# A change to a kernel

A Trainium2 kernel in raw Bass. Each change is traced through the code before it is run; then its result is given, and at the end why.

## The inputs

From the reference program:

~~~python
D_MODEL = 1024
BATCH = 1
SEQ = 256
DEPTH = 1
DEC_BATCH = 1
DEC_SEQ = 1024
PAST_LEN = 512
GRID_W = 64
HEAD_DIM = 128
N_HEADS = D_MODEL // HEAD_DIM
N_KV_HEADS = N_HEADS // 4
Q_BLOCK = 128
ROPE_THETA = 10000.0
ATTN_W = N_HEADS * HEAD_DIM
KV_W = N_KV_HEADS * HEAD_DIM
POOL_WINDOWS = (2, 4, 8, 16)
POOL_GROUPS = len(POOL_WINDOWS)
POOL_W = D_MODEL // 2
POOL_GC = POOL_W // POOL_GROUPS
IN_W = ATTN_W + 2 * KV_W + POOL_W + 2 * D_MODEL
N_EXP_GROUPS = 4
EXP_PER_GROUP = 4
N_EXPERTS = N_EXP_GROUPS * EXP_PER_GROUP
TOP_K = 2
D_EXPERT = 256
EPS = 1e-6
kernel_name = "hybrid_diffusion_prefix_gqa_pool_hiermoe_step"
_drawn_inputs = setup_inputs
def setup_inputs(seed: int = 0) -> dict:
    key = jax.random.key(seed)
    ks = jax.random.split(key, 26)
    f32 = jnp.float32
    nrm = lambda k, shape, s: jax.random.normal(k, shape, f32) * s
    return {
        'x_prompt': nrm(ks[0], (BATCH, SEQ, D_MODEL), 1.0),
        'x_sample': nrm(ks[1], (DEC_BATCH, DEC_SEQ, D_MODEL), 1.0),
        'cache_k': nrm(ks[2], (DEC_BATCH, DEPTH, PAST_LEN, N_KV_HEADS, HEAD_DIM), 1.0),
        'cache_v': nrm(ks[3], (DEC_BATCH, DEPTH, PAST_LEN, N_KV_HEADS, HEAD_DIM), 1.0),
        'c': nrm(ks[4], (DEC_BATCH, D_MODEL), 1.0),
        'c_ctx': nrm(ks[5], (D_MODEL,), 1.0),
        'norm1_g': 1.0 + nrm(ks[6], (DEPTH, D_MODEL), 0.02),
        'norm2_g': 1.0 + nrm(ks[7], (DEPTH, D_MODEL), 0.02),
        'w_ada': nrm(ks[8], (DEPTH, D_MODEL, 6 * D_MODEL), 0.5 * D_MODEL ** -0.5),
        'b_ada': nrm(ks[9], (DEPTH, 6 * D_MODEL), 0.02),
        'w_in': nrm(ks[10], (DEPTH, D_MODEL, IN_W), D_MODEL ** -0.5),
        'q_norm_g': 1.0 + nrm(ks[11], (DEPTH, HEAD_DIM), 0.02),
        'k_norm_g': 1.0 + nrm(ks[12], (DEPTH, HEAD_DIM), 0.02),
        'w_pool': nrm(ks[13], (DEPTH, POOL_GROUPS, POOL_GC, POOL_GC), POOL_GC ** -0.5),
        'pool_scale': 1.0 + nrm(ks[14], (DEPTH, POOL_W), 0.02),
        'w_branch_a': nrm(ks[15], (DEPTH, ATTN_W, D_MODEL), ATTN_W ** -0.5),
        'w_branch_b': nrm(ks[16], (DEPTH, POOL_W, D_MODEL), POOL_W ** -0.5),
        'w_out': nrm(ks[17], (DEPTH, D_MODEL, D_MODEL), D_MODEL ** -0.5),
        'w_router_group': nrm(ks[18], (DEPTH, D_MODEL, N_EXP_GROUPS), D_MODEL ** -0.5),
        'w_router_expert': nrm(ks[19], (DEPTH, D_MODEL, N_EXPERTS), D_MODEL ** -0.5),
        'w_exp_gate': nrm(ks[20], (DEPTH, N_EXPERTS, D_MODEL, D_EXPERT), D_MODEL ** -0.5),
        'w_exp_up': nrm(ks[21], (DEPTH, N_EXPERTS, D_MODEL, D_EXPERT), D_MODEL ** -0.5),
        'w_exp_down': nrm(ks[22], (DEPTH, N_EXPERTS, D_EXPERT, D_MODEL), D_EXPERT ** -0.5),
        'final_norm_g': 1.0 + nrm(ks[23], (D_MODEL,), 0.02),
    }
def setup_inputs(seed=0):
    import zlib
    import numpy as np
    out = dict(_drawn_inputs(seed))
    spreads = {}
    factors = {'cache_k': 8.0,
     'cache_v': 8.0,
     'norm1_g': 2.887,
     'norm2_g': 5.567,
     'q_norm_g': 8.0,
     'k_norm_g': 3.092,
     'pool_scale': 8.0,
     'final_norm_g': 2.902}
    for name, (base, spread) in spreads.items():
        noise = np.random.default_rng([zlib.crc32(name.encode()), seed]).standard_normal(out[name].shape)
        drawn = base * np.exp(spread * noise) if base else spread * noise
        out[name] = __import__('jax').numpy.asarray(drawn.astype(out[name].dtype))
    for name, factor in factors.items():
        out[name] = (out[name] * factor).astype(out[name].dtype)
    return out
~~~

## The kernel

This version passes the check below. Parts that the changes do not touch are left out, as marked.

~~~python
from collections import namedtuple
from contextlib import ExitStack
import numpy as np
import concourse.bass as bass
from concourse import mybir
ALU = mybir.AluOpType
ACT = mybir.ActivationFunctionType
AX = mybir.AxisListType
F32 = mybir.dt.float32
F32R = mybir.dt.float32r
I32 = mybir.dt.int32
P = 128
D = 1024
CTX, LAT, PAST = 256, 1024, 512
TOK = CTX + LAT
TILES = TOK // P
CTX_TILES = CTX // P
KC = D // P
HEADS, KV, HD = 8, 2, 128
GRP = HEADS // KV
KEYS = TOK + PAST
KEY_TILES = KEYS // P
LAT_KEYS = LAT + PAST
EG, EPG, NE, FE = 4, 4, 16, 256
# ... lines 25 to 27 left out
PAIR = 2 * P
QUAD = 32
N_ADA = 6 * D // PAIR
GROUPS = [(0, 512), (512, 512), (1024, 256)]
# ... lines 32 to 35 left out
HALF = TILES // 2
# ... lines 37 to 43 left out
        self.eng, self.sem, self.n, self.extra = eng, sem, 0, 0
    def step(self, ins):
        ins.then_inc(self.sem, 1)
        self.n += 1
        self.eng.wait_ge(self.sem, self.extra + self.n)
    def enter(self, i, per):
        self.start, self.per, self.extra = self.n, per, i * per
# ... lines 51 to 53 left out
def build(nc, io, last_block=99):
    with ExitStack() as ctx:
        base = (nc.sbuf_base + 31) // 32 * 32
        def at(name, shape, dt, off):
            return nc.alloc_sbuf_tensor_at(name, shape, dt, offset=base + off)
        early = []
        passed = nc.alloc_semaphore("passed")
        def sem(name):
            early.append(nc.alloc_semaphore(name))
            return early[-1]
        KB = 1024
        RA, RHL, RKV, RW, RS, RC = 0, 40 * KB, 120 * KB, 176 * KB, 200 * KB, 205 * KB
        psum = ctx.enter_context(nc.psum_tensor("psum", [P, 4096], F32))
# ... lines 67 to 71 left out
        ident = small("ident", [P, P])
# ... lines 73 to 91 left out
        h_hi = at("h_hi", [P, KC, TOK], F32R, RHL)
        h_lo = at("h_lo", [P, KC, TOK], F32R, RHL + 40 * KB)
        xt = at("xt", [P, TILES, D], F32, RA)
        xnT = at("xnT", [P, KC, TOK], F32, RKV)
        ada = [at(f"ada{j}", [P, KC, PAIR], F32, RKV + (40 + 8 * j) * KB) for j in range(2)]
# ... lines 97 to 104 stand in the diff
        sq_junk = at("sq_junk", [P, D], F32, RHL)
# ... lines 106 to 112 left out
        qT = at("qT", [P, HEADS, TOK], F32, RA)
# ... lines 114 to 118 left out
        kT_hi = at("kT_hi", [P, KV, KEYS], F32R, RKV)
# ... lines 120 to 132 stand in the diff
        XP_PAIRS, GATE_PAIRS, Q_PAIRS = 2, 8, 4
        G0, Q0, K0, V0 = 2, 10, 14, 15
        N_PAIRS = 16
        def pass_wait(pool):
            pool.sem_inc(passed, 1)
        par_sets = (0, 1536)
        AUX = (3072, 3584)
# ... lines 140 to 149 stand in the diff
                sp.dma_start(cc[:], io["cvec"]).then_inc(s["c_in"], 16)
# ... lines 151 to 204 left out
                load_w(V0)
# ... lines 206 to 220 stand in the diff
            @block.tensor
            def _(pe):
# ... lines 223 to 324 left out
                def sums(n, j):
                    pe.wait_ge(s[f"sq_r{j}"], n + 1)
                    for t in range(TILES):
                        a = par_sets[j] + TOK + t
                        mm = pe.matmul(psum[:, a:a + 96], sq[j][:, t * P:(t + 1) * P], ones[:, 0:96], start=True, stop=True)
                    mm.then_inc(s["ss_mm"], 1)
                def spread(n, j):
                    pe.wait_ge(s["rt_r"], 2 * n + j + 1)
                    pe.wait_ge(s["rs_out"], 2 * (2 * n + j))
                    for t in range(TILES):
                        a = par_sets[j] + TOK + t * P if t < CTX_TILES else AUX[0] + (t - CTX_TILES) * P
                        mm = pe.transpose(psum[:, a:a + P], rt[:, t:t + 1].broadcast_to([P, P]), ident[:])
                    mm.then_inc(s["rs_mm"], 1)
                def hooks(n, j):
                    return {2: lambda: sums(n, j), 5: lambda: spread(n, j)}
                with pe.Fori(0, Q_PAIRS) as i:
# ... lines 341 to 360 stand in the diff
                    act.wait_ge(s["xT_ps"], t + 1)
# ... lines 362 to 380 left out
                def split(n, j):
                    act.wait_ge(s["w_in0"], 16 * (n + 1))
                    act.wait_ge(s[f"mm{j}"], n)
                    nc.scalar.copy(w_hi[j][:], w_raw[:, :, j * P:(j + 1) * P]).then_inc(s[f"w_hi{j}"], 1)
# ... lines 385 to 442 left out
                    root(4, j)
# ... lines 444 to 461 stand in the diff
            def _(pool):
                def split(n, j):
                    pool.wait_ge(s[f"w_hi{j}"], n + 1)
                    nc.gpsimd.tensor_tensor(w_lo[j][:], w_raw[:, :, j * P:(j + 1) * P], w_hi[j][:], ALU.subtract).then_inc(s[f"w_lo{j}"], 1)
# ... lines 466 to 479 left out
                for j in range(2):
# ... lines 481 to 489 stand in the diff
            def _(dve):
# ... lines 491 to 638 left out
                with dve.Fori(0, Q_PAIRS) as i:
                    own.enter(i, 24)
                    for j in range(2):
# ... lines 642 to 644 left out
                        dve.sem_inc(s["q_fin"], 1)
                    own.leave(Q_PAIRS)
# ... lines 647 to 673 stand in the diff
        H_LO_POOL = (3, 7)
# ... lines 675 to 680 left out
        SCALE = HD ** -0.5
# ... lines 682 to 687 stand in the diff
            qt = u - 8 * kv
# ... lines 689 to 696 stand in the diff
            return 4 * x.u + g
        def banks_scored(x, g):
# ... lines 699 to 706 stand in the diff
                    after(x, g)
                    if g < GRP - 1:
                        head(x, g + 1)
                if n is not None:
# ... lines 711 to 726 stand in the diff
                        own.enter(i, per)
# ... lines 728 to 730 left out
                    if own:
# ... lines 732 to 748 stand in the diff
                sp.wait_ge(s["a_fill"], 16 * (TILES + 2))
            @block.tensor
            def _(pe):
                def head(x, g):
# ... lines 753 to 771 left out
                def block_(x, g):
# ... lines 773 to 783 left out
                def tail(x):
                    for c in range(x.keys // P)[-3:]:
# ... lines 786 to 793 stand in the diff
                        pe.matmul(o, sq_hi[:, g, :], kT_lo[:, x.kv, 0:CTX], start=False, stop=False)
                        mm = pe.matmul(o, sq_lo[:, g, :], kT_hi[:, x.kv, 0:CTX], start=False, stop=True)
# ... lines 796 to 803 stand in the diff
                        mm.then_inc(s["c_turned"], 1)
                def short_value(z):
                    x = short[z]
                    pe.wait_ge(s["c_pv_out"], z)
                    for c, copied in enumerate(("c_out_a", "c_out_d")):
# ... lines 809 to 815 stand in the diff
                    act.wait_ge(s["a_neg_max"], 4 * x.u + g + 1)
                    if g == 0 and (not isinstance(x.u, int) or x.u > 1):
                        for b in range(3):
                            act.wait_ge(s[f"a_turned{b}"], 4 * x.u - 4)
                    nc.scalar.activation(prob[x.par][:, g, 0:x.keys], psum[:, SC:SC + x.keys], ACT.Exp, bias=nmax[:, x.par, g:g + 1],
                                         scale=SCALE, accum_out=esum[:, x.par, g:g + 1]).then_inc(s["a_exped"], 1)
                def block_(x, g):
# ... lines 823 to 827 left out
                def tail(x):
# ... lines 829 to 831 left out
                def short_score(z):
# ... lines 833 to 837 left out
                def short_turn(z):
                    act.wait_ge(s["c_turned"], 2 * z + 1)
                    nc.scalar.copy(sprobT[0][:], psum[:, TC[0]:TC[0] + 512]).then_inc(s["c_out_a"], 1)
                def short_value(z):
                    x = short[z]
# ... lines 843 to 849 stand in the diff
                    if not isinstance(x.u, int) or x.u > 1:
# ... lines 851 to 856 left out
                    nc.gpsimd.tensor_tensor(q_lo[x.par][:], q, q_hi[x.par][:], ALU.subtract).then_inc(s["a_q_lo_r"], 1)
                def head(x, g):
# ... lines 859 to 878 stand in the diff
                def head(x, g):
                    for b in range(3):
                        dve.wait_ge(s["a_scored"], banks_scored(x, g) + b + 1)
                        ins = nc.vector.reduce_max(rmax[:, b:b + 1], psum[:, SC + 512 * b:SC + 512 * (b + 1)], AX.X)
                    own.step(ins)
                    own.step(nc.vector.reduce_max(rmax[:, 3:4], rmax[:, 0:3], AX.X))
                    nc.vector.tensor_scalar(nmax[:, x.par, g:g + 1], rmax[:, 3:4], -SCALE, None, ALU.mult).then_inc(s["a_neg_max"], 1)
                def block_(x, g):
# ... lines 887 to 889 left out
                def after(x, g):
# ... lines 891 to 894 left out
                def short_score(z):
# ... lines 896 to 899 left out
                def short_norm(z):
                    dve.wait_ge(s["c_exped"], GRP * (z + 1))
                    dve.wait_ge(s["c_normed"], z)
                    own.step(nc.vector.reciprocal(short_inv[:], short_sum[:]))
                    nc.vector.tensor_tensor(sprob[:], sprob[:], short_inv[:].unsqueeze(2).broadcast_to([P, GRP, CTX]), ALU.mult).then_inc(s["c_normed"], 1)
# ... lines 905 to 911 stand in the diff
            @block.sync
# ... lines 913 to 939 stand in the diff
                    else:
# ... lines 941 to 945 left out
            def _(pe):
                def product(o, w_h, w_l, j, a_hi, a_lo, k0, k1, sem_, ready=None, hooks={}):
# ... lines 948 to 956 left out
                    mm.then_inc(sem_, 1)
# ... lines 958 to 973 stand in the diff
                    branches(i + 1, 0)
                    branches(i + 1, 1)
                def merged_ready(k):
# ... lines 977 to 987 left out
                def out(n, j, ready=None, hooks={}):
                    pe.wait_ge(s[f"m_wo_hi{j}"], n + 1)
# ... lines 990 to 998 stand in the diff
                    out(i + 1, 1, hooks={3: lambda: turn(i + 1, 0)})
                turn(3, 1)
            @block.scalar
# ... lines 1002 to 1015 stand in the diff
                def split_wo(n, j):
# ... lines 1017 to 1023 stand in the diff
                for k in range(KC):
                    act.wait_ge(s["m_merged"], k + 1)
                    nc.scalar.copy(h_hi[:, k, :], merged[:, k, :]).then_inc(s["m_mg_hi"], 1)
                def out(n, j, more=True):
                    act.wait_ge(s[f"m_mmO{j}"], n + 1)
                    for q, (g, w) in enumerate(STREAMS):
                        nc.scalar.mul(ost[j][:, g:g + w], psum[:, par_sets[j] + g:par_sets[j] + g + w],
                                      gate1[:, 2 * j + q:2 * j + q + 1]).then_inc(s[f"m_ost_r{j}"], 1)
                    if more:
                        split_wo(n + 1, j)
# ... lines 1034 to 1048 left out
            def _(pool):
                def split_wm(n, j):
                    pool.wait_ge(s[f"m_wm_hi{j}"], n + 1)
                    nc.gpsimd.tensor_tensor(wm_lo[j][:], wm_raw[:, :, j * P:(j + 1) * P], wm_hi[j][:], ALU.subtract).then_inc(s[f"m_wm_lo{j}"], 1)
# ... lines 1053 to 1059 stand in the diff
                def split_wo(n, j):
                    pool.wait_ge(s[f"m_wo_hi{j}"], n + 1)
                    nc.gpsimd.tensor_tensor(wo_lo[j][:], wo_raw[:, :, j * P:(j + 1) * P], wo_hi[j][:], ALU.subtract).then_inc(s[f"m_wo_lo{j}"], 1)
# ... lines 1063 to 1071 left out
            def _(dve):
                own = Tally(dve, s["m_dve_c"])
                for k in range(KC):
# ... lines 1075 to 1095 stand in the diff
                for k in range(KC):
                    if k not in H_LO_POOL:
                        dve.wait_ge(s["m_mg_hi"], k + 1)
                        nc.vector.tensor_tensor(h_lo[:, k, :], merged[:, k, :], h_hi[:, k, :], ALU.subtract).then_inc(s["m_mg_lo_d"], 1)
                dve.wait_ge(s["m_x_in"], 16)
                with dve.Fori(0, 4) as i:
                    for j in range(2):
                        for q, (g, w) in enumerate(GROUPS):
                            dve.wait_ge(s["m_o_turn"], 6 * i + 3 * j + q + 1)
                            bank = AUX[(3 * j + q) % 2]
                            v = x1[:, g // P:(g + w) // P, bass.ds((2 * i + j) * P, P)]
# ... lines 1107 to 1112 stand in the diff
        route = at("route", [P, ROUTE_W], F32, RHL + 72 * KB)
        r_at = [RKV + 48 * KB]
        def routed(name, shape, dt=F32):
# ... lines 1116 to 1134 left out
        sums = routed("sums", [P, NE, NE])
# ... lines 1136 to 1287 left out
                nc.gpsimd.tensor_copy(before_r[:], tabs["before"]).then_inc(s["r_tabs"], 1)
# ... lines 1289 to 1812 left out
def kernel(**inputs):
# ... lines 1814 to 1817 left out
    arrays = layouts({name: _np.asarray(a) for name, a in inputs.items()})
# ... lines 1819 to 1829 stand in the diff
~~~

## The check

Each version is built for the chip and then run in the instruction-level simulator with its race detector on. The run must end, and the outputs must be finite and agree with the reference within bounds. A version can fail by a data race, a semaphore race, a deadlock, NaN or inf, wrong values, a read of memory that it has not written, or a refusal by the build. The simulator fills memory that was never written with NaN and refuses most reads of bytes that still belong to an earlier tile.

## Change 1, to the kernel above

~~~diff
--- before.py
+++ after.py
@@ -97,8 +97,10 @@
         ada_raw = [at(f"ada_raw{j}", [P, KC, PAIR], F32, RHL + o * KB) for j, o in enumerate((20, 60, 30, 70))]
         ada_first_buf = ada + ada_raw + ada
         w_raw = at("w_raw", [P, KC, PAIR], F32, RW)
-        w_hi = [at(f"w_hi{j}", [P, KC, P], F32R, RW + (8 + 8 * j) * KB) for j in range(2)]
-        w_lo = [at(f"w_lo{j}", [P, KC, P], F32R, RW + (12 + 8 * j) * KB) for j in range(2)]
+        w_hi = [at(f"w_hi{j}", [P, KC, P], F32R, RW + (8 + 4 * j) * KB) for j in range(2)]
+        w_lo = [at(f"w_lo{j}", [P, KC, P], F32R, RW + (16 + 4 * j) * KB) for j in range(2)]
+        v_hi = at("v_hi", [P, 2, KC, P], F32R, RW + 8 * KB)
+        v_lo = at("v_lo", [P, 2, KC, P], F32R, RW + 16 * KB)
         stage = at("stage", [P, TOK], F32, RS)
         cs32 = at("cs32", [P, KC, QUAD], F32, RS)
         sel = at("sel", [P, QUAD], F32, RS + KB)
@@ -120,13 +122,14 @@
         kT_lo = at("kT_lo", [P, KV, KEYS], F32R, RKV + 14 * KB)
         vals = at("vals", [P, KEY_TILES, KV * HD], F32, RKV + 28 * KB)
         kraw = [stage, at("kraw1", [P, TOK], F32, RKV + 40 * KB)]
-        vraw = [stage, at("vraw1", [P, TOK], F32, RHL)]
+        sq_hi = at("sq_hi", [P, GRP, P], F32R, RW)
+        sq_lo = at("sq_lo", [P, GRP, P], F32R, RW + 2 * KB)
         kc_raw = at("kc_raw", [P, KV, PAST], F32, RHL + 8 * KB)
         s = {}
         for n in ("eps_r x_ss rs_used consts rope wpool_in icnt_in x_sq x_scaled xT_ps xT_outa xT_outd c_in c_sig c_silu fa_mm fa_rows fa_turn fa_mods ada_mm0 ada_mm1 ada_rows0 ada_rows1 ada_turn mods_r0 mods_r1 ada_in0 ada_in1 "
                   "mods_b h_raw h_hi_r h_lo_r w_in0 w_hi0 w_hi1 w_lo0 w_lo1 mm0 mm1 ps_free0 ps_free1 pad0 xp_in xp_used "
                   "d_done gate_r0 gate_r1 gate_st0 gate_st1 py_ps py_out py_st sq_r0 sq_r1 ss_mm rt_sq rt_r rs_mm rs_out q_raw q_sin q_cos q_fin "
-                  "k_fin k_hi k_lo kout v_raw vout v_ps v_out_a v_out_d cache_in cache_hi cache_lo dve_c").split():
+                  "k_fin k_hi k_lo kout vout v_mm v_out_a v_out_d cache_in cache_hi cache_lo sq_first dve_c").split():
             s[n] = sem("b1_" + n)
         x_in = [sem(f"x_in{t}") for t in range(TILES)]
         ada_first = [sem(f"ada_first{b}") for b in range(8)]
@@ -140,10 +143,8 @@
         ROWS_AT = AUX[0]
         FIRST = (0, 4, 1, 5, 2, 6, 3, 7)
         X_BUFS = 4
-        def v_chunk(n):
-            j, (g, w) = n // 3, GROUPS[n % 3]
-            return (vals[:, g // P:(g + w) // P, j * HD:(j + 1) * HD],
-                    psum[:, AUX[n % 2]:AUX[n % 2] + w].rearrange("p (t d) -> p t d", d=P))
+        def v_pair(p):
+            return vals[:, 2 * p:2 * p + 2, :].rearrange("p t n -> p (t n)"), psum[:, 512 * p:512 * (p + 1)]
         with nc.Block() as block:
             @block.sync
             def _(sp):
@@ -206,15 +207,14 @@
                 for j in range(2):
                     sp.wait_ge(s["q_raw"], HEADS + j + 1)
                     sp.dma_start(io["out_k"][j], kraw[j][:, 0:CTX]).then_inc(s["kout"], 16)
-                for j in range(2):
-                    sp.wait_ge(s["v_raw"], j + 1)
-                    if j == 1:
-                        sp.dma_start(kc_raw[:], io["cache_k"]).then_inc(s["cache_in"], 16)
-                        sp.wait_ge(s["k_fin"], 2)
-                        sp.dma_start(vals[:, TILES:KEY_TILES, :], io["cache_v"]).then_inc(s["cache_in"], 16)
-                    sp.dma_start(io["out_v"][j], vraw[j][:, 0:CTX]).then_inc(s["vout"], 16)
                 sp.wait_ge(s["kout"], 32)
-                sp.wait_ge(s["vout"], 32)
+                sp.wait_ge(s["k_lo"], 2)
+                sp.dma_start(vals[:, TILES:KEY_TILES, :], io["cache_v"]).then_inc(s["cache_in"], 16)
+                sp.wait_ge(s["v_out_a"], 1)
+                sp.dma_start(io["out_v"].rearrange("(t p) n -> p t n", p=P), vals[:, 0:CTX_TILES, :]).then_inc(s["vout"], 16)
+                sp.wait_ge(s["v_mm"], TILES)
+                sp.dma_start(kc_raw[:], io["cache_k"]).then_inc(s["cache_in"], 16)
+                sp.wait_ge(s["vout"], 16)
                 for j in range(2):
                     sp.wait_ge(s[f"gate_st{j}"], 16 * GATE_PAIRS)
                 sp.wait_ge(s["cache_in"], 32)
@@ -341,20 +341,26 @@
                     project(i + Q0, 1, hooks=hooks(i, 0))
                     project(i + Q0 + 1, 0, hooks=hooks(i, 1))
                 project(K0, 1, hooks=hooks(4, 0))
-                project(V0, 0, hooks=hooks(4, 1))
-                project(V0, 1)
+                def v_tile(t):
+                    o = psum[:, t * KV * HD:(t + 1) * KV * HD]
+                    h = slice(t * P, (t + 1) * P)
+                    for k in range(KC):
+                        pe.matmul(o, h_hi[:, k, h], v_hi[:, :, k, :], start=(k == 0), stop=False)
+                        pe.matmul(o, h_hi[:, k, h], v_lo[:, :, k, :], start=False, stop=False)
+                        mm = pe.matmul(o, h_lo[:, k, h], v_hi[:, :, k, :], start=False, stop=(k == KC - 1))
+                    mm.then_inc(s["v_mm"], 1)
                 for j in range(2):
-                    pe.wait_ge(s["v_raw"], j + 1)
-                    for q, (g, w) in enumerate(GROUPS):
-                        n = 3 * j + q
-                        if n == 0:
-                            pe.wait_ge(s["rs_out"], 20)
-                        if n >= 2:
-                            pe.wait_ge(s["v_out_d" if n % 2 else "v_out_a"], n // 2)
-                        for r in range(w // P):
-                            mm = pe.transpose(psum[:, AUX[n % 2] + r * P:AUX[n % 2] + (r + 1) * P],
-                                              vraw[j][:, g + r * P:g + (r + 1) * P], ident[:])
-                        mm.then_inc(s["v_ps"], 1)
+                    pe.wait_ge(s[f"w_hi{j}"], V0 + 1)
+                    pe.wait_ge(s[f"w_lo{j}"], V0 + 1)
+                pe.wait_ge(s["ps_free0"], V0)
+                for t in range(TILES):
+                    if t == 6:
+                        pe.wait_ge(s["ps_free1"], V0)
+                    v_tile(t)
+                    if t == 1:
+                        sums(4, 1)
+                    if t == 3:
+                        spread(4, 1)
             @block.scalar
             def _(act):
                 def act_out(t):
@@ -444,18 +450,11 @@
                 for j in range(2):
                     act.wait_ge(s["k_fin"], j + 1)
                     nc.scalar.copy(kT_hi[:, j, 0:TOK], kraw[j][:]).then_inc(s["k_hi"], 1)
-                act.wait_ge(s["k_lo"], 2)
-                act.wait_ge(s["kout"], 32)
-                for j in range(2):
-                    act.wait_ge(s[f"mm{j}"], V0 + 1)
-                    if j == 1:
-                        act.wait_ge(s["mm1"], V0 + 1)
-                    nc.scalar.copy(vraw[j][:], psum[:, par_sets[j]:par_sets[j] + TOK]).then_inc(s["v_raw"], 1)
                 act.wait_ge(s["q_fin"], HEADS)
                 act.wait_ge(s["k_fin"], 2)
-                for n in range(0, 6, 2):
-                    act.wait_ge(s["v_ps"], n + 1)
-                    nc.scalar.copy(*v_chunk(n)).then_inc(s["v_out_a"], 1)
+                for p in range(0, HALF, 2):
+                    act.wait_ge(s["v_mm"], 2 * p + 2)
+                    nc.scalar.copy(*v_pair(p)).then_inc(s["v_out_a"], 1)
                 act.wait_ge(s["cache_in"], 32)
                 nc.scalar.copy(kT_hi[:, :, TOK:KEYS], kc_raw[:]).then_inc(s["cache_hi"], 1)
             @block.gpsimd
@@ -481,9 +480,14 @@
                     split(V0, j)
                     pool.wait_ge(s["q_sin"], HEADS + j + 1)
                     nc.gpsimd.tensor_tensor(kraw[j][:, CTX:TOK], kraw[j][:, CTX:TOK], cos[:], ALU.mult).then_inc(s["q_cos"], 1)
+                pool.wait_ge(s["q_fin"], HEADS)
                 for j in range(2):
                     pool.wait_ge(s["k_hi"], j + 1)
                     nc.gpsimd.tensor_tensor(kT_lo[:, j, 0:TOK], kraw[j][:], kT_hi[:, j, 0:TOK], ALU.subtract).then_inc(s["k_lo"], 1)
+                pool.wait_ge(s["w_lo1"], N_PAIRS)
+                nc.gpsimd.tensor_copy(sq_hi[:], qT[:, 0:GRP, 0:P]).then_inc(s["sq_first"], 1)
+                pool.wait_ge(s["sq_first"], 1)
+                nc.gpsimd.tensor_tensor(sq_lo[:], qT[:, 0:GRP, 0:P], sq_hi[:], ALU.subtract).then_inc(s["sq_first"], 1)
                 pool.wait_ge(s["cache_hi"], 1)
                 nc.gpsimd.tensor_tensor(kT_lo[:, :, TOK:KEYS], kc_raw[:], kT_hi[:, :, TOK:KEYS], ALU.subtract).then_inc(s["cache_lo"], 1)
             @block.vector
@@ -647,27 +651,33 @@
                 for j in range(2):
                     norm_rope(4, j, kraw[j][:], lambda a, b: kraw[j][a:b, CTX:TOK])
                     dve.sem_inc(s["k_fin"], 1)
-                for n in range(1, 6, 2):
-                    dve.wait_ge(s["v_ps"], n + 1)
-                    nc.vector.tensor_copy(*v_chunk(n)).then_inc(s["v_out_d"], 1)
+                dve.wait_ge(s["k_lo"], 2)
+                for p in range(1, HALF, 2):
+                    dve.wait_ge(s["v_mm"], 2 * p + 2)
+                    nc.vector.tensor_copy(*v_pair(p)).then_inc(s["v_out_d"], 1)
         if last_block == 1:
             return dict(vals=vals, qT=qT, kT_hi=kT_hi, kT_lo=kT_lo, mods=mods)
         nc.clear_and_free_semaphores(early)
         nc.all_engine_barrier()
-        pool_hi = at("pool_hi", [P, 4, TOK], F32R, RKV)
-        pool_lo = at("pool_lo", [P, 4, TOK], F32R, RKV + 20 * KB)
-        pool_raw = at("pool_raw", [P, 4, TOK], F32, RKV + 20 * KB)
-        KM = KC + 4
-        wm_hi = [at(f"wm_hi{j}", [P, KM, P], F32R, RKV + (42 + 12 * j) * KB) for j in range(2)]
-        wm_lo = [at(f"wm_lo{j}", [P, KM, P], F32R, RKV + (48 + 12 * j) * KB) for j in range(2)]
-        wm_raw = at("wm_raw", [P, KM, PAIR], F32, RW + 12 * KB)
+        early.clear()
+        POOL_AT = (44, 49, 54, 68)
+        pool_hi = [at(f"pool_hi{k}", [P, TOK], F32R, RHL + (24 + 5 * k) * KB) for k in range(4)]
+        pool_lo = [at(f"pool_lo{k}", [P, TOK], F32R, RHL + POOL_AT[k] * KB) for k in range(4)]
+        pool_raw = [at(f"pool_raw{k}", [P, TOK], F32, RHL + POOL_AT[k] * KB) for k in range(4)]
+        wb_raw = [at(f"wb_raw{b}", [P, 4, P], F32, RW + (12 + 2 * b) * KB) for b in range(3)]
+        wb_lo = [at(f"wb_lo{b}", [P, 4, P], F32R, RW + (12 + 2 * b) * KB) for b in range(3)]
+        wb_hi = [at(f"wb_hi{b}", [P, 4, P], F32R, RW + (18 + 2 * b) * KB) for b in range(3)]
+        gbuf = [stage, at("gbuf1", [P, TOK], F32, RHL + 73 * KB)]
+        wm_raw = at("wm_raw", [P, KC, PAIR], F32, RW)
+        wm_hi = [at(f"wm_hi{j}", [P, KC, P], F32R, RW + (8 + 4 * j) * KB) for j in range(2)]
+        wm_lo = [at(f"wm_lo{j}", [P, KC, P], F32R, RW + (16 + 4 * j) * KB) for j in range(2)]
         merged = at("merged", [P, KC, TOK], F32, RA)
-        wo_raw = at("wo_raw", [P, KC, PAIR], F32, RW + 12 * KB)
-        wo_hi = [at(f"wo_hi{j}", [P, KC, P], F32R, RKV + (42 + 8 * j) * KB) for j in range(2)]
-        wo_lo = [at("wo_lo0", [P, KC, P], F32R, RKV + 46 * KB), at("wo_lo1", [P, KC, P], F32R, RW + 20 * KB)]
-        ost = [stage, at("ost1", [P, TOK], F32, RKV)]
+        wo_raw = at("wo_raw", [P, KC, PAIR], F32, RKV)
+        wo_hi = [at(f"wo_hi{j}", [P, KC, P], F32R, RKV + (8 + 4 * j) * KB) for j in range(2)]
+        wo_lo = [at(f"wo_lo{j}", [P, KC, P], F32R, RKV + (16 + 4 * j) * KB) for j in range(2)]
+        ost = [stage, at("ost1", [P, TOK], F32, RKV + 24 * KB)]
         x1 = at("x1", [P, TILES, D], F32, RA)
-        for n in ("wm_in wm_hi0 wm_hi1 wm_lo0 wm_lo1 at_hi at_lo_d at_lo_p pl_in pl_hi pl_lo ga_in0 ga_in1 gb_in mmA mmB a_out b_out merged "
+        for n in ("wm_in wm_hi0 wm_hi1 wm_lo0 wm_lo1 at_hi at_lo_d at_lo_p ga_in bg_in0 bg_in1 mmA a_out merged "
                   "mg_hi mg_lo_d mg_lo_p wo_in wo_hi0 wo_hi1 wo_lo0 wo_lo1 mmO0 mmO1 ost_r0 ost_r1 o_turn o_add "
                   "x_in dve_c act_c").split():
             s["m_" + n] = sem("b3_" + n)
@@ -682,6 +692,8 @@
         for n in ("q_hi_r q_lo_r scored neg_max exped normed turned0 turned1 turned2 t_out0 t_out1 t_out2 "
                   "pv0 pv1 pv2 pv_unit pv_out dve_c fill zero").split():
             s["a_" + n] = sem("b2_" + n)
+        for n in "pl_in pl_hi pl_lo w_in0 w_in1 w_in2 w_hi w_lo gb_in0 gb_in1 mm out st0 st1".split():
+            s["g_" + n] = sem("b2_pool_" + n)
         for n in "q_hi q_lo scored neg_max exped normed turned out_a out_d pv pv_out".split():
             s["c_" + n] = sem("b2_short_" + n)
         def latent(u, kv):
@@ -689,8 +701,6 @@
             return Unit(u, kv, (qt + CTX_TILES) * P, None, LAT_KEYS, CTX)
         units = [latent(u, u // 8)._replace(par=u % 2) for u in range(16)]
         short = [Unit(z, z // 2, z % 2 * P, 0, CTX, 0) for z in range(4)]
-        sq_hi = at("sq_hi", [P, GRP, P], F32R, RW)
-        sq_lo = at("sq_lo", [P, GRP, P], F32R, RW + 2 * KB)
         sprob = at("sprob", [P, GRP, CTX], F32, RW + 4 * KB)
         sprobT = [at(f"sprobT{c}", [P, GRP * P], F32, RW + (8 + 2 * c) * KB) for c in range(2)]
         def uses(x, g):
@@ -699,8 +709,9 @@
             return 12 * x.u + 3 * g
         def chunks(x, g):
             return range(3 * g, 3 * g + 3)
+        FILLS = [((), ()), ((), range(0, 4)), (range(4, 7), range(7, 11)), (range(11, 14), range(14, 18)), (range(18, 21), range(21, 24))]
         def over_units(eng, head, block_, after, tail, own=None, per=0, short_score=lambda z: None, short_norm=lambda z: None,
-                       short_turn=lambda z: None, short_value=lambda z: None):
+                       short_turn=lambda z: None, short_value=lambda z: None, fill=lambda f: None, ready=lambda: None, merge_weights=lambda: None):
             def step(w, x, n):
                 for g in range(GRP):
                     block_(w, g)
@@ -711,16 +722,25 @@
                     head(n, 0)
                 tail(w)
             for g in range(GRP + 1):
-                head(units[g // GRP], g % GRP)
+                if g < GRP:
+                    head(units[0], g)
                 if g:
                     short_turn(g - 1)
+                for f in FILLS[g][0]:
+                    fill(f)
+                if g:
+                    short_value(g - 1)
                 if g < GRP:
                     short_score(g)
                     after(units[0], g)
-                if g:
-                    short_value(g - 1)
-                if g < GRP:
                     short_norm(g)
+                else:
+                    pass
+                if g == 0:
+                    ready()
+                for f in FILLS[g][1]:
+                    fill(f)
+            head(units[1], 0)
             for kv in range(KV):
                 with eng.Fori(0, 3) as i:
                     if own:
@@ -732,17 +752,41 @@
                         own.leave(3)
                 for u in ((7, 8) if kv == 0 else (15,)):
                     step(units[u - 1], units[u], units[u + 1] if u < 15 else None)
+                if kv == 0:
+                    merge_weights()
             for g in range(GRP):
                 block_(units[15], g)
             tail(units[15])
-        SS, TC, SV = 1536, (2560, 3072), 3584
+        SS, TC, SV = 1536, (1536, 2048), 2560
+        FILL_PS = (3072, 3584)
         def turned_out(eng, copy, x, g, b, m):
             eng.wait_ge(s[f"a_turned{b}"], m + 1)
             copy(probT[b][g % 2][:], psum[:, TP + 512 * b:TP + 512 * b + 512]).then_inc(s[f"a_t_out{b}"], 1)
         with nc.Block() as block:
             @block.sync
             def _(sp):
-                sp.dma_start(wm_raw[:], io["w_merge"][0]).then_inc(s["m_wm_in"], 16)
+                for k in range(4):
+                    sp.dma_start(pool_raw[k][:], io["poolT"][k]).then_inc(s["g_pl_in"], 16)
+                def load_wb(c):
+                    sp.dma_start(wb_raw[c % 3][:], io["w_merge"][c // 2, :, KC:KC + 4, c % 2 * P:(c % 2 + 1) * P]).then_inc(s[f"g_w_in{c % 3}"], 16)
+                def load_gb(c):
+                    sp.dma_start(gbuf[c % 2][:], io["gates"][KC + c]).then_inc(s[f"g_gb_in{c % 2}"], 16)
+                for c in range(3):
+                    load_wb(c)
+                for c in range(2):
+                    load_gb(c)
+                for c in range(KC):
+                    sp.wait_ge(s["g_out"], 3 * (c + 1))
+                    sp.dma_start(io["gates"][KC + c], gbuf[c % 2][:]).then_inc(s[f"g_st{c % 2}"], 16)
+                    if c + 3 < KC:
+                        load_wb(c + 3)
+                    if c + 2 < KC:
+                        sp.wait_ge(s[f"g_st{c % 2}"], 16 * (c // 2 + 1))
+                        load_gb(c + 2)
+                for j in range(2):
+                    sp.wait_ge(s[f"g_st{j}"], 16 * KC // 2)
+                sp.wait_ge(s["c_turned"], 8)
+                sp.dma_start(wm_raw[:], io["w_merge"][0, :, 0:KC, :]).then_inc(s["m_wm_in"], 16)
                 sp.wait_ge(s["a_zero"], 1)
                 for t in range(TILES + 2):
                     sp.dma_start(io["y_sum"][t * P:(t + 1) * P, :], stage[:, 0:D]).then_inc(s["a_fill"], 16)
@@ -786,8 +830,10 @@
                         values(x, c)
                 def short_score(z):
                     x = short[z]
-                    pe.wait_ge(s["c_q_lo"], z + 1)
-                    pe.wait_ge(s["c_exped"], GRP * z)
+                    if z:
+                        pe.wait_ge(s["c_q_lo"], z)
+                        pe.wait_ge(s["c_out_a"], z)
+                        pe.wait_ge(s["c_out_d"], z)
                     for g in range(GRP):
                         o = psum[:, SS + CTX * g:SS + CTX * (g + 1)]
                         pe.matmul(o, sq_hi[:, g, :], kT_hi[:, x.kv, 0:CTX], start=True, stop=False)
@@ -796,8 +842,6 @@
                     mm.then_inc(s["c_scored"], 1)
                 def short_turn(z):
                     pe.wait_ge(s["c_normed"], z + 1)
-                    pe.wait_ge(s["c_out_a"], z)
-                    pe.wait_ge(s["c_out_d"], z)
                     for c in range(2):
                         for h in range(GRP):
                             mm = pe.transpose(psum[:, TC[c] + h * P:TC[c] + (h + 1) * P], sprob[:, h, c * P:(c + 1) * P], ident[:])
@@ -809,7 +853,22 @@
                         pe.wait_ge(s[copied], z + 1)
                         mm = pe.matmul(psum[:, SV:SV + 512], vals[:, c, x.kv * HD:(x.kv + 1) * HD], sprobT[c][:], start=(c == 0), stop=(c == 1))
                     mm.then_inc(s["c_pv"], 1)
-                over_units(pe, head, block_, lambda x, g: None, tail, short_score=short_score, short_turn=short_turn, short_value=short_value)
+                def fill(f):
+                    c, (g, w) = f // 3, GROUPS[f % 3]
+                    if f == 0:
+                        pe.wait_ge(s["g_pl_hi"], 4)
+                        pe.wait_ge(s["g_pl_lo"], 4)
+                    if f % 3 == 0:
+                        pe.wait_ge(s["g_w_hi"], c + 1)
+                        pe.wait_ge(s["g_w_lo"], c + 1)
+                    if f >= 2:
+                        pe.wait_ge(s["g_out"], f - 1)
+                    for k in range(4):
+                        for w_, b in ((wb_hi, pool_hi), (wb_hi, pool_lo), (wb_lo, pool_hi)):
+                            mm = pe.matmul(psum[:, FILL_PS[f % 2]:FILL_PS[f % 2] + w], w_[c % 3][:, k, :], b[k][:, g:g + w],
+                                           start=(k == 0 and b is pool_hi and w_ is wb_hi), stop=(k == 3 and w_ is wb_lo))
+                    mm.then_inc(s["g_mm"], 1)
+                over_units(pe, head, block_, lambda x, g: None, tail, short_score=short_score, short_turn=short_turn, short_value=short_value, fill=fill)
             @block.scalar
             def _(act):
                 def head(x, g):
@@ -843,7 +902,26 @@
                     act.wait_ge(s["c_pv"], z + 1)
                     nc.scalar.copy(qT[:, x.kv * GRP:(x.kv + 1) * GRP, x.tok:x.tok + P],
                                    psum[:, SV:SV + 512].rearrange("p (h n) -> p h n", n=P)).then_inc(s["c_pv_out"], 1)
-                over_units(act, head, block_, lambda x, g: None, tail, short_score=short_score, short_turn=short_turn, short_value=short_value)
+                def split_wb(c):
+                    act.wait_ge(s[f"g_w_in{c % 3}"], 16 * (c // 3 + 1))
+                    if c >= 3:
+                        act.wait_ge(s["g_mm"], 3 * (c - 2))
+                    nc.scalar.copy(wb_hi[c % 3][:], wb_raw[c % 3][:]).then_inc(s["g_w_hi"], 1)
+                def ready():
+                    act.wait_ge(s["g_pl_in"], 64)
+                    for k in range(4):
+                        nc.scalar.copy(pool_hi[k][:], pool_raw[k][:]).then_inc(s["g_pl_hi"], 1)
+                    for c in range(2):
+                        split_wb(c)
+                def fill(f):
+                    if f % 3 == 0 and f // 3 + 2 < KC:
+                        split_wb(f // 3 + 2)
+                def merge_weights():
+                    act.wait_ge(s["m_wm_in"], 16)
+                    for j in range(2):
+                        nc.scalar.copy(wm_hi[j][:], wm_raw[:, :, j * P:(j + 1) * P]).then_inc(s[f"m_wm_hi{j}"], 1)
+                over_units(act, head, block_, lambda x, g: None, tail, short_score=short_score, short_turn=short_turn, short_value=short_value,
+                           fill=fill, ready=ready, merge_weights=merge_weights)
             @block.gpsimd
             def _(pool):
                 def split(x):
@@ -859,20 +937,18 @@
                     if g == 0:
                         split(x)
                 def short_score(z):
+                    if z == 0:
+                        return
                     x = short[z]
                     pool.wait_ge(s["c_scored"], z)
                     q = qT[:, x.kv * GRP:(x.kv + 1) * GRP, x.tok:x.tok + P]
                     nc.gpsimd.tensor_copy(sq_hi[:], q).then_inc(s["c_q_hi"], 1)
-                    pool.wait_ge(s["c_q_hi"], z + 1)
+                    pool.wait_ge(s["c_q_hi"], z)
                     nc.gpsimd.tensor_tensor(sq_lo[:], q, sq_hi[:], ALU.subtract).then_inc(s["c_q_lo"], 1)
-                def short_value(z):
-                    if z == len(short) - 1:
-                        pool.wait_ge(s["m_wm_in"], 16)
-                        nc.gpsimd.tensor_copy(wm_hi[0][:], wm_raw[:, :, 0:P]).then_inc(s["m_wm_hi0"], 1)
-                        pool.wait_ge(s["m_wm_hi0"], 1)
-                        nc.gpsimd.tensor_tensor(wm_lo[0][:], wm_raw[:, :, 0:P], wm_hi[0][:], ALU.subtract).then_inc(s["m_wm_lo0"], 1)
-                nc.gpsimd.memset(stage[:, 0:D], 0.0).then_inc(s["a_zero"], 1)
-                over_units(pool, head, lambda x, g: None, lambda x, g: None, lambda x: None, short_score=short_score, short_value=short_value)
+                def merge_weights():
+                    pool.wait_ge(s["g_st0"], 16 * KC // 2)
+                    nc.gpsimd.memset(stage[:, 0:D], 0.0).then_inc(s["a_zero"], 1)
+                over_units(pool, head, lambda x, g: None, lambda x, g: None, lambda x: None, short_score=short_score, merge_weights=merge_weights)
             @block.vector
             def _(dve):
                 own = Tally(dve, s["a_dve_c"])
@@ -905,7 +981,29 @@
                 def short_turn(z):
                     dve.wait_ge(s["c_turned"], 2 * z + 2)
                     nc.vector.tensor_copy(sprobT[1][:], psum[:, TC[1]:TC[1] + 512]).then_inc(s["c_out_d"], 1)
-                over_units(dve, head, block_, after, lambda x: None, own, 24, short_score, short_norm, short_turn)
+                def low_wb(c):
+                    dve.wait_ge(s["g_w_hi"], c + 1)
+                    nc.vector.tensor_tensor(wb_lo[c % 3][:], wb_raw[c % 3][:], wb_hi[c % 3][:], ALU.subtract).then_inc(s["g_w_lo"], 1)
+                def ready():
+                    for k in range(4):
+                        dve.wait_ge(s["g_pl_hi"], k + 1)
+                        nc.vector.tensor_tensor(pool_lo[k][:], pool_raw[k][:], pool_hi[k][:], ALU.subtract).then_inc(s["g_pl_lo"], 1)
+                    for c in range(2):
+                        low_wb(c)
+                def fill(f):
+                    c, (g, w) = f // 3, GROUPS[f % 3]
+                    if f % 3 == 0:
+                        dve.wait_ge(s[f"g_gb_in{c % 2}"], 16 * (c // 2 + 1))
+                    dve.wait_ge(s["g_mm"], f + 1)
+                    v = gbuf[c % 2][:, g:g + w]
+                    nc.vector.tensor_tensor(v, v, psum[:, FILL_PS[f % 2]:FILL_PS[f % 2] + w], ALU.mult).then_inc(s["g_out"], 1)
+                    if f % 3 == 0 and c + 2 < KC:
+                        low_wb(c + 2)
+                def merge_weights():
+                    for j in range(2):
+                        dve.wait_ge(s[f"m_wm_hi{j}"], 1)
+                        nc.vector.tensor_tensor(wm_lo[j][:], wm_raw[:, :, j * P:(j + 1) * P], wm_hi[j][:], ALU.subtract).then_inc(s[f"m_wm_lo{j}"], 1)
+                over_units(dve, head, block_, after, lambda x: None, own, 24, short_score, short_norm, short_turn, fill=fill, ready=ready, merge_weights=merge_weights)
         if last_block == 2:
             return dict(qT=qT)
         with nc.Block() as block:
@@ -913,27 +1011,30 @@
             def _(sp):
                 def load_wm(n):
                     sp.wait_ge(s["m_wm_lo1"], n)
-                    sp.dma_start(wm_raw[:], io["w_merge"][bass.ds(n, 1)].rearrange("o p k n -> p (o k) n")).then_inc(s["m_wm_in"], 16)
+                    sp.dma_start(wm_raw[:], io["w_merge"][bass.ds(n, 1), :, 0:KC, :].rearrange("o p k n -> p (o k) n")).then_inc(s["m_wm_in"], 16)
                 def load_wo(n):
                     sp.wait_ge(s["m_wo_lo1"], n)
                     sp.dma_start(wo_raw[:], io["w_out"][bass.ds(n, 1)].rearrange("o p k n -> p (o k) n")).then_inc(s["m_wo_in"], 16)
-                sp.dma_start(pool_raw[:], io["poolT"].rearrange("c p n -> p c n")).then_inc(s["m_pl_in"], 16)
+                load_wo(0)
+                sp.dma_start(stage[:], io["gates"][0]).then_inc(s["m_ga_in"], 16)
                 sp.wait_ge(s["m_at_hi"], KC)
                 sp.wait_ge(s["m_at_lo_d"], KC - len(H_LO_POOL))
                 sp.wait_ge(s["m_at_lo_p"], len(H_LO_POOL))
-                def load_gates(n, j):
+                def load_bg(n, j):
                     sp.dma_start(merged[:, bass.ds(2 * n + j, 1), :].rearrange("p o n -> p (o n)"),
-                                 io["gates"][bass.ds(2 * n + j, 1)].rearrange("o p n -> p (o n)")).then_inc(s[f"m_ga_in{j}"], 16)
-                    sp.wait_ge(s["m_merged"], 2 * n + j)
-                    sp.dma_start(stage[:], io["gates"][bass.ds(2 * n + j + KC, 1)].rearrange("o p n -> p (o n)")).then_inc(s["m_gb_in"], 16)
+                                 io["gates"][bass.ds(2 * n + j + KC, 1)].rearrange("o p n -> p (o n)")).then_inc(s[f"m_bg_in{j}"], 16)
+                def load_ga(m):
+                    sp.wait_ge(s["m_merged"], m)
+                    sp.dma_start(stage[:], io["gates"][bass.ds(m, 1)].rearrange("o p n -> p (o n)")).then_inc(s["m_ga_in"], 16)
                 with sp.Fori(0, 3) as i:
-                    load_gates(i, 0)
+                    load_bg(i, 0)
+                    load_bg(i, 1)
                     load_wm(i + 1)
-                    load_gates(i, 1)
-                load_gates(3, 0)
-                sp.wait_ge(s["m_wm_lo1"], 4)
-                load_wo(0)
-                load_gates(3, 1)
+                    load_ga(2 * i + 1)
+                    load_ga(2 * i + 2)
+                load_bg(3, 0)
+                load_bg(3, 1)
+                load_ga(KC - 1)
                 for k in range(KC):
                     if k in H_LO_POOL:
                         sp.wait_ge(s["m_mg_lo_p"], H_LO_POOL.index(k) + 1)
@@ -958,16 +1059,12 @@
                 def attn_ready(k):
                     pe.wait_ge(s["m_at_hi"], k + 1)
                     pe.wait_ge(s["m_at_lo_p"], H_LO_POOL.index(k) + 1) if k in H_LO_POOL else pe.wait_ge(s["m_at_lo_d"], lo_before[k] + 1)
-                def pool_ready(k):
-                    pe.wait_ge(s["m_pl_hi"], k + 1)
-                    pe.wait_ge(s["m_pl_lo"], k + 1)
                 def branches(n, j, first=False):
                     pe.wait_ge(s[f"m_wm_hi{j}"], n + 1)
                     pe.wait_ge(s[f"m_wm_lo{j}"], n + 1)
-                    pe.wait_ge(s["m_a_out"], 2 * n + j)
-                    product(par_sets[0], wm_hi, wm_lo, j, h_hi, h_lo, 0, KC, s["m_mmA"], attn_ready if first else None)
-                    pe.wait_ge(s["m_b_out"], 2 * n + j)
-                    product(par_sets[1], wm_hi, wm_lo, j, pool_hi, pool_lo, KC, KM, s["m_mmB"], pool_ready if first else None)
+                    if not isinstance(n, int) or n:
+                        pe.wait_ge(s["m_a_out"], 2 * n + j - 1)
+                    product(par_sets[j], wm_hi, wm_lo, j, h_hi, h_lo, 0, KC, s["m_mmA"], attn_ready if first else None)
                 branches(0, 0, True)
                 branches(0, 1)
                 with pe.Fori(0, 3) as i:
@@ -990,9 +1087,9 @@
                     pe.wait_ge(s[f"m_wo_lo{j}"], n + 1)
                     pe.wait_ge(s[f"m_ost_r{j}"], 2 * n)
                     product(par_sets[j], wo_hi, wo_lo, j, h_hi, h_lo, 0, KC, s[f"m_mmO{j}"], ready, hooks)
+                pe.wait_ge(s["m_a_out"], KC - 1)
+                out(0, 0, merged_ready)
                 pe.wait_ge(s["m_a_out"], KC)
-                out(0, 0, merged_ready)
-                pe.wait_ge(s["m_b_out"], KC)
                 out(0, 1, hooks={3: lambda: turn(0, 0)})
                 with pe.Fori(0, 3) as i:
                     out(i + 1, 0, hooks={3: lambda: turn(i, 1)})
@@ -1002,14 +1099,10 @@
             def _(act):
                 def split_wm(n, j):
                     act.wait_ge(s["m_wm_in"], 16 * (n + 1))
-                    act.wait_ge(s["m_mmB"], 2 * n - 1 + j) if not isinstance(n, int) or n else None
+                    act.wait_ge(s["m_mmA"], 2 * n - 1 + j)
                     nc.scalar.copy(wm_hi[j][:], wm_raw[:, :, j * P:(j + 1) * P]).then_inc(s[f"m_wm_hi{j}"], 1)
                 for k in range(KC):
                     nc.scalar.copy(h_hi[:, k, :], qT[:, k, :]).then_inc(s["m_at_hi"], 1)
-                act.wait_ge(s["m_pl_in"], 16)
-                for k in range(4):
-                    nc.scalar.copy(pool_hi[:, k, :], pool_raw[:, k, :]).then_inc(s["m_pl_hi"], 1)
-                split_wm(0, 1)
                 with act.Fori(0, 3) as i:
                     split_wm(i + 1, 0)
                     split_wm(i + 1, 1)
@@ -1017,7 +1110,6 @@
                     act.wait_ge(s["m_wo_in"], 16 * (n + 1))
                     act.wait_ge(s[f"m_mmO{j}"], n)
                     nc.scalar.copy(wo_hi[j][:], wo_raw[:, :, j * P:(j + 1) * P]).then_inc(s[f"m_wo_hi{j}"], 1)
-                act.wait_ge(s["m_mmB"], KC - 1)
                 split_wo(0, 0)
                 split_wo(0, 1)
                 act.wait_ge(s["m_mmA"], KC)
@@ -1053,7 +1145,6 @@
                 for k in H_LO_POOL:
                     pool.wait_ge(s["m_at_hi"], k + 1)
                     nc.gpsimd.tensor_tensor(h_lo[:, k, :], qT[:, k, :], h_hi[:, k, :], ALU.subtract).then_inc(s["m_at_lo_p"], 1)
-                split_wm(0, 1)
                 with pool.Fori(0, 3) as i:
                     split_wm(i + 1, 0)
                     split_wm(i + 1, 1)
@@ -1075,21 +1166,15 @@
                     if k not in H_LO_POOL:
                         dve.wait_ge(s["m_at_hi"], k + 1)
                         nc.vector.tensor_tensor(h_lo[:, k, :], qT[:, k, :], h_hi[:, k, :], ALU.subtract).then_inc(s["m_at_lo_d"], 1)
-                for k in range(4):
-                    dve.wait_ge(s["m_pl_hi"], k + 1)
-                    nc.vector.tensor_tensor(pool_lo[:, k, :], pool_raw[:, k, :], pool_hi[:, k, :], ALU.subtract).then_inc(s["m_pl_lo"], 1)
                 with dve.Fori(0, 4) as i:
-                    own.enter(i, 6)
+                    own.enter(i, 4)
                     for j in range(2):
                         v = merged[:, bass.ds(2 * i + j, 1), :].rearrange("p o n -> p (o n)")
-                        dve.wait_ge(s[f"m_ga_in{j}"], 16 * (i + 1))
+                        dve.wait_ge(s["m_ga_in"], 32 * i + 16 * (j + 1))
                         dve.wait_ge(s["m_mmA"], 2 * i + j + 1)
-                        own.step(nc.vector.tensor_tensor(v, v, psum[:, par_sets[0]:par_sets[0] + TOK], ALU.mult))
+                        own.step(nc.vector.tensor_tensor(stage[:], stage[:], psum[:, par_sets[j]:par_sets[j] + TOK], ALU.mult))
                         dve.sem_inc(s["m_a_out"], 1)
-                        dve.wait_ge(s["m_gb_in"], 32 * i + 16 * (j + 1))
-                        dve.wait_ge(s["m_mmB"], 2 * i + j + 1)
-                        own.step(nc.vector.tensor_tensor(stage[:], stage[:], psum[:, par_sets[1]:par_sets[1] + TOK], ALU.mult))
-                        dve.sem_inc(s["m_b_out"], 1)
+                        dve.wait_ge(s[f"m_bg_in{j}"], 16 * (i + 1))
                         own.step(nc.vector.tensor_tensor(v, v, stage[:], ALU.add))
                         dve.sem_inc(s["m_merged"], 1)
                     own.leave(4)
@@ -1107,6 +1192,8 @@
                             nc.vector.tensor_tensor(v, v, psum[:, bank:bank + w].rearrange("p (t n) -> p t n", n=P), ALU.add).then_inc(s["m_o_add"], 1)
         if last_block == 3:
             return dict(x1=x1)
+        nc.clear_and_free_semaphores(early)
+        nc.all_engine_barrier()
         h2 = at("h2", [P, TILES, D], F32, RHL)
         h2T = [at(f"h2T{j}", [P, KC, P], F32, RHL + (40 + 4 * j) * KB) for j in range(2)]
         rowb = at("rowb", [P, 6, D], F32, RHL + 48 * KB)
@@ -1819,11 +1906,11 @@
     nc = _bacc.Bacc("TRN2", target_bir_lowering=False, num_devices=1)
     f32 = _mybir.dt.float32
     io = {name: nc.dram_tensor("in_" + name, a.shape, f32, kind="ExternalInput").ap() for name, a in arrays.items()}
-    for name, shape in (("y", (TOK, D)), ("out_k", (KV, HD, CTX)), ("out_v", (KV, HD, CTX))):
+    for name, shape in (("y", (TOK, D)), ("out_k", (KV, HD, CTX)), ("out_v", (CTX, KV * HD))):
         io[name] = nc.dram_tensor(name, shape, f32, kind="ExternalOutput").ap()
     for name, shape in (("gates", (2 * KC, P, TOK)), ("poolT", (4, P, TOK)), ("h2d", (TOK, D)), ("y_sum", (TOK + 2 * P, D))):
         io[name] = nc.dram_tensor(name, shape, f32).ap()
     build(nc, io)
     r = _run(nc, [{"in_" + name: a for name, a in arrays.items()}], core_ids=[0]).results[0]
-    cache = [r[name].transpose(2, 0, 1).reshape(1, 1, CTX, KV, HD) for name in ("out_k", "out_v")]
+    cache = [r["out_k"].transpose(2, 0, 1).reshape(1, 1, CTX, KV, HD), r["out_v"].reshape(1, 1, CTX, KV, HD)]
     return r["y"][:CTX].reshape(1, CTX, D), r["y"][CTX:].reshape(1, LAT, D), cache[0], cache[1]
~~~

### Trace

1. The diff, in order.
 - SBUF: w_hi/w_lo repacked, v_hi/v_lo alias them. vraw goes; sq_hi/sq_lo move to block 1.
 - Semaphores v_mm and sq_first arrive, v_raw and v_ps go. v_pair replaces v_chunk.
 - SP block 1: cache and out_v order. PE: v_tile. ACT, Pool and DVE: v copies, sq split.
 - Blocks 2/3 buffers: pool_*, wb_*, gbuf, wm_*, wo_*. early.clear(). g_ semaphores.
 - over_units: fill, ready, merge_weights. TC and SV banks move; FILL_PS arrives.
 - Block 2 per-engine fills. Block 3: one product per chunk, new gate loads.
 - Semaphore clear after block 3. out_v shape on the host.

2. v weights. A w_hi slot is KC*P*4 = 4096 bytes, so slots at RW+8 and RW+12 KB form v_hi[:, 0] and v_hi[:, 1]; lo is the same at RW+16 and RW+20. `v_hi[:, :, k, :]` is 2x128 = 256 columns. PE waits `w_hi{j}` and `w_lo{j}` at V0+1 = 16, so the bytes are written under the old names first.

3. v PSUM. Tile t writes columns 256t to 256t+255: tiles 0 to 9 use 0..2559, two per bank. Does tile 5 (1280..1535) overwrite the row-scale columns of (4,0), at par_sets[0]+TOK = 1280? spread(4,1) runs after tile 3 and waits `rs_out` at 2*(2*4+1) = 18, so index 8's two reads are done; tile 4, in the same bank, comes after too. Tile 6 starts at 1536 after `ps_free1` reaches 15. sums(4,1) and spread(4,1) use 2816 upward, which no v tile writes.

4. v copies. HALF = 5: ACT takes p = 0, 2, 4, DVE p = 1, 3, each after v_mm 2p+2; the tenth increment serves p = 4. Each pair is its own bank, so a copy does not collide with later tiles. out_v waits v_out_a 1, which is tiles 0 and 1 and therefore all 256 context tokens. cache_k overwrites h_hi bytes only after v_mm 10. cache_v at RKV+38..42 KB overlaps kraw1 at 40; `kout` 32 and `k_lo` 2 both precede it. cache_in reaches 32 with both loads landed.

5. sq_hi/sq_lo lie over w_raw. `w_lo1` at 16 means the last w_raw reader has finished: w_hi precedes w_lo, and w_lo0 is earlier on the same queue. The Trainium skill warns that consecutive Pool instructions are no barrier between cores; here each core reuses its own partitions, and `sq_first` 1 is waited before the subtraction. Block 2 needs c_q_lo only from z = 1, and Pool's counts shift by one with it.

6. Fill waits. f = 0: pool hi/lo at 4, w_hi and w_lo at 1. f = 2 waits g_out 1, the reader of the same FILL_PS bank; f = 23 waits 22. wb slot 0 is reloaded for c = 3 after g_out 3. ACT's split_wb(3) waits g_w_in0 32 and g_mm 3. DVE's low_wb(3) runs after g_out 4, so SP's g_out 3 cannot hang on it. gbuf[0] for c = 2: SP waits g_st0 16, then loads, and DVE waits g_gb_in0 32. For c = 5, ACT at fill 9 waits g_mm 9, already issued by PE. No cycle appears.

7. Short units. SS spans 1536..2559 and TC reuses 1536 and 2048. short_turn waits c_normed z+1, which follows the exponentials, so the scores are read by then. short_score(z) waits c_out_a and c_out_d at z. SV is at 2560, and short_value waits c_pv_out z.

8. SV against the main loop. The main turns use TP+512b. If TP is 1536, bank b = 2 is SV. Is ACT's last copy from SV (c_pv_out 4) ordered before unit 0's first turn there? The fills after short_value wait on DVE only, and head(units[1], 0) on ACT comes after the copy, but PE's printed lines show no wait for it. TP, and the waits in PE's head, block_ and turn, are in left-out lines. The suspicion stays open; a bank conflict would be the form it takes.

9. Region reuse. pool_hi, pool_lo and gbuf1 share RHL with the attention buffers, whose offsets are left out. Unit 1's exponential waits a_neg_max, which DVE issues after g_mm 24, so a prob buffer over pool_hi is ordered. wm_raw (RW..8 KB) overwrites sq and sprob after c_turned 8; wm_hi and wm_lo follow m_wm_in, hence g_st and g_mm 24, and ACT itself waited c_pv 4 for sprobT. The stage memset waits g_st0 64, four even chunks stored.

10. Block 3. PE branches m waits a_out m-1, which releases the set used by m-2; sets 0..1279 and 1536..2815 share no bank. split_wm(1, 0) waits mmA 1 and (1, 1) waits 2. DVE at i = 1, j = 0 waits m_ga_in 48, the third gate load, which was issued after m_merged 2. load_wm(3) needs wm_lo1 3, hence mmA 4, hence a_out 2, whose gate 1 SP has already loaded. Two tally steps for each of two j equal `enter(i, 4)`. out(0, 0) waits a_out 7 and out(0, 1) waits 8. wo buffers and ost1 lie on RKV, dead after attention.

11. Semaphore lists. early.clear() follows the first clear, so the second clear takes only names created since. g_st, a_fill and the block 3 loads are all waited in their blocks. The host reshape matches out_v's token-major layout.

12. Weighing. Every printed new count and overlay closes. The riskiest new access is PE's spread and v tiles over live row-scale columns, closed by `pe.wait_ge(s["rs_out"], 2 * (2 * n + j))`. Step 8 remains possible as a race, but rests on unseen lines. The forecast is a pass, with a PSUM race next.

Verdict before the run: it passes the check (chance of passing: 60 in 100).

### Result

The version read memory that it had not written, or went out of bounds.

~~~text
RuntimeError: Attempt to read data for sbuf tensor v_hi_87 (id: 44) accessed memory that's potentially conflicting with
  - w_hi0_83 (line 58, 
~~~

## Trying a fix

The message says that a read of `v_hi_87` (id 44) touched bytes conflicting with `w_hi0_83`; the text is cut after "line 58, ". The change places `v_hi` at RW+8 KB for 8 KB, over the slots of `w_hi` at RW+8 and RW+12 KB, and `v_lo` likewise at RW+16 KB. ACT's `split` writes only `w_hi[j]` and Pool's only `w_lo[j]`; no instruction writes `v_hi` or `v_lo`. `v_tile` then reads `v_hi[:, :, k, :]`. The waits at `V0 + 1` order that read, as step 2 says, but the bytes still belong to the tensors written. The repair must give writer and reader one allocation. Slicing `w_hi` and `w_lo` from `v_hi` and `v_lo` keeps the 256-column matmul and the layout. The other printed overlays are rewritten under the name that reads them.

~~~diff
--- before.py
+++ after.py
@@ -98,8 +98,8 @@
         ada_first_buf = ada + ada_raw + ada
         w_raw = at("w_raw", [P, KC, PAIR], F32, RW)
-        w_hi = [at(f"w_hi{j}", [P, KC, P], F32R, RW + (8 + 4 * j) * KB) for j in range(2)]
-        w_lo = [at(f"w_lo{j}", [P, KC, P], F32R, RW + (16 + 4 * j) * KB) for j in range(2)]
         v_hi = at("v_hi", [P, 2, KC, P], F32R, RW + 8 * KB)
         v_lo = at("v_lo", [P, 2, KC, P], F32R, RW + 16 * KB)
+        w_hi = [v_hi[:, j, :, :] for j in range(2)]
+        w_lo = [v_lo[:, j, :, :] for j in range(2)]
         stage = at("stage", [P, TOK], F32, RS)
         cs32 = at("cs32", [P, KC, QUAD], F32, RS)
~~~

Both splits now write slices of the tensors that `v_tile` reads, at unchanged addresses and with unchanged waits, so the refusal should go. Each `w_hi[j]` becomes an access pattern that is sliced again; a left-out use that needs a tensor handle would fail at build. The first fault stopped the run in block 1, so blocks 2 and 3 are untested: step 8's ordering of the copy from `SV` before the main turns stays the chief risk. Chance of passing: 66 in 100.

The patched version failed with a data race.

~~~text
PsumBankConflict: PSUM bank conflict (core 0): PE WRITE(psum) and the earlier Activation READ(psum) both use PSUM bank 5, partitions 0-31, and nothing orders them: the earlier instruction is Activation instruction #188 and engine PE is only synchronized with Activation instructions through #187. Two engines may not access one 2048-byte PSUM bank within the same 32-partition quadrant at the same time, reads included and whether or not their bytes overlap (here partitions 0-127 on Activation and 0-127 on PE): the bank is one single-ported RAM per partition and the hardware does not arbitrate. On trn2 the NEFF runs to completion and NRT reports TRAINIUM_NC_ERROR_TYPE_PSUM_COLLISION (NRT_EXEC_COMPLETED_WITH_ERR, code 1004), a colliding read can return corrupted data and a colliding Activation or DVE write is mostly dropped; measured for every pairing of a PE write, an Activation read or write and a DVE read or write in one block, clean across quadrants and across banks. Order the two with a semaphore wait, or put them on different banks. (neuron-cc's scheduler fences such pairs, in a pas
~~~

### A second try, on top of the first

The first fault is gone: the refusal does not return, and another fault that it hid shows, the one step 8 left open. Bank 5 starts at column 2560, which the change made `SV`. Activation's #187 and #188 are likely `short_turn(3)`, whose `c_out_a` PE waits for, and `short_value(3)`, which copies `SV` and raises `c_pv_out` to 4. PE's `short_value(z)` waits for `c_pv_out` only up to z, at most 3. Fills 21 to 23 wait on `g_out` alone, so PE likely reaches the first main turn in bank 5 without being ordered after #188's read; the message is cut before its end. PE must wait for `c_pv_out` 4. After the last fill is the earliest place that costs no fill its start. DVE's last `FILL_PS` reads, likewise unawaited there, get `g_out` 24.

~~~diff
--- before.py
+++ after.py
@@ -869,4 +869,7 @@
                                            start=(k == 0 and b is pool_hi and w_ is wb_hi), stop=(k == 3 and w_ is wb_lo))
                     mm.then_inc(s["g_mm"], 1)
+                    if f == 3 * KC - 1:
+                        pe.wait_ge(s["c_pv_out"], len(short))
+                        pe.wait_ge(s["g_out"], 3 * KC)
                 over_units(pe, head, block_, lambda x, g: None, tail, short_score=short_score, short_turn=short_turn, short_value=short_value, fill=fill)
             @block.scalar
~~~

All of PE's main-loop writes now follow the last short copy and the last fill read. Neither wait can close a cycle: ACT's copy needs only `c_pv` 4, and DVE's fill 23 only `g_mm` 24 and a gate load already released, all before PE waits. The counts, 4 and 24, are the totals raised. Region reuse over left-out offsets, and block 3, which the run has not been shown to reach, remain the risk. Chance of passing: 75 in 100.

The patched version passed the check.

The run confirms both patches together; the patched version was not run on a chip. The `c_pv_out` wait cures the collision. Both waits also hold PE's `head(units[1], 0)` until that copy and the last fill read are done, which the collision in bank 5 is not shown to need. No run tested the `g_out` 24 wait alone, and its need, like the colliding turn's identity, was inferred past left-out lines. "Fills 21 to 23 wait on `g_out` alone" is false: fill 21 also waits `g_w_hi` and `g_w_lo` 8.

## Why change 1 failed

Two rules decide the case. The first comes from the check's statement: ownership goes by the tensor written, not by address. Before the change the projections read `w_hi` and `w_lo` under the names that ACT and Pool write, and `vals` was filled from `vraw`, so the printed lines read those bytes under no second name that had not first written them.

On a chip the old version would read the intended bytes: same offsets, same dtype, and PE waits `w_hi{j}` and `w_lo{j}` at `V0 + 1`. For this fault only the checker objects.

The second rule is in the Trainium skill's page on PSUM: two engines on one bank and quadrant need a semaphore between them, whichever bytes they touch; where the two accesses meet, the chip reports a collision and a read can return wrong data. That fault is real on a chip. Before the change `SV` stood at 3584 and no fills ran; what ordered its last copy then is in left-out lines.

The trace in hindsight. Step 2 went wrong. It saw the overlay and closed it with "the bytes are written under the old names first", treating an address match and a semaphore wait as enough. That sentence states the fault. The `at(...)` declarations and `v_hi[:, :, k, :]` showed it before the run.

Step 8 asked whether PE's later turns could meet ACT's last read of `SV`, and the second run answered with a race in that bank; the patched version adds the missing wait. Its phrase "wait on DVE only" is not exact: PE's `fill(21)` also waits `g_w_hi` 8 from ACT, but ACT posts that at fill 15, before its last copy from `SV`, so the printed fills do not order that copy before the main turns, and the second message says that nothing else does.

Step 12's "Every printed new count and overlay closes" is false because of step 2. It was right to name a PSUM race as the next risk, but forecast a pass with step 8 open.

To carry over. When a change lays a second tensor name over the bytes of another to read them, check that the last write of those bytes before the read is under the reading name; for most reads matching addresses and semaphores do not satisfy this checker, while views of one tensor do. When it moves a PSUM buffer to another bank, find what orders each access to that buffer against every access to the bank by another engine, reads included.
